# A change to a kernel

A Trainium2 kernel in raw Bass. Each change is traced through the code before it is run; then its result is given, and at the end why.

## The inputs

From the reference program:

~~~python
D_MODEL = 1024
BATCH = 1
SEQ = 512
DEPTH = 2
GRID_W = 64
CTX_LEN = 256
HEAD_DIM = 64
D_MIX = D_MODEL
A_HEADS = D_MIX // (2 * HEAD_DIM)
A_DIM = A_HEADS * HEAD_DIM
B_Q_HEADS = D_MIX // (2 * HEAD_DIM)
B_KV_HEADS = max(1, B_Q_HEADS // 4)
B_Q_DIM = B_Q_HEADS * HEAD_DIM
B_KV_DIM = B_KV_HEADS * HEAD_DIM
C_HEADS = D_MIX // HEAD_DIM
C_DIM = C_HEADS * HEAD_DIM
EVEN_SPLITS = (3 * A_DIM, A_DIM, A_HEADS, A_HEADS, A_HEADS, A_HEADS, B_Q_DIM, B_KV_DIM, B_KV_DIM)
IN_EVEN = sum(EVEN_SPLITS)
IN_ODD = 3 * C_DIM
SHORT_CONV = 3
DELTA_CHUNK = 64
Q_BLOCK = 128
NA_ROWS_MAX = 8
NA_COLS = 16
ROPE_THETA = 10000.0
N_EXPERTS = 16
EXPERT_FF = D_MODEL
EC_CAPACITY = 2
N_EVEN = (DEPTH + 1) // 2
N_ODD = DEPTH // 2
EPS = 1e-6
F32 = jnp.float32
kernel_name = 'hybrid_deltanet_gqa_natten_ecmoe_dit'
~~~

The reference program's inputs, by name, type and shape:

~~~text
x: float32 [1, 512, 1024]
c: float32 [1, 1024]
ctx: float32 [1, 256, 1024]
c_ctx: float32 [1024]
ada_w: float32 [2, 1024, 6144]
ada_b: float32 [2, 6144]
ln1_g: float32 [2, 1024]
ln2_g: float32 [2, 1024]
even_w_in: float32 [1, 1024, 2848]
even_conv_w: float32 [1, 3, 1536]
even_a_log: float32 [1, 2, 8]
even_dt_bias: float32 [1, 2, 8]
even_out_norm_g: float32 [1, 64]
even_q_norm_g: float32 [1, 64]
even_k_norm_g: float32 [1, 64]
even_w_out: float32 [1, 1024, 1024]
odd_w_in: float32 [1, 1024, 3072]
odd_rpb: float32 [1, 16, 15, 31]
odd_w_out: float32 [1, 1024, 1024]
router_w: float32 [2, 1024, 16]
expert_w_gate: float32 [2, 16, 1024, 1024]
expert_w_up: float32 [2, 16, 1024, 1024]
expert_w_down: float32 [2, 16, 1024, 1024]
final_norm_g: float32 [1024]
~~~

## The kernel

This version passes the check below. Parts that the changes do not touch are left out, as marked.

~~~python
from contextlib import ExitStack
import numpy as np
import concourse.bass as bass
from concourse import mybir
from concourse.alu_op_type import AluOpType as ALU
ACT = mybir.ActivationFunctionType
AX = mybir.AxisListType.X
F32 = mybir.dt.float32
P = 128
D = 1024
KT = D // P
CTX, LAT = 256, 512
TOK = CTX + LAT
CT, LT = CTX // P, LAT // P
NT = CT + LT
HD = 64
# ... lines 17 to 25 left out
AK = 2 * AH * HD
CONV_TILES = 3 * AH * HD // P
# ... lines 28 to 56 left out
        first = np.clip(qc - 8, 0, 48)
# ... lines 58 to 97 left out
    def __init__(self, eng, sem):
        self.eng, self.sem, self.count = eng, sem, 0
# ... lines 100 to 109 left out
def bc(ap, shape):
    return ap.broadcast_to(shape)
def build(nc, t, out):
    ctx = ExitStack()
    with ctx:
        def sb(name, words):
            return ctx.enter_context(nc.sbuf_tensor(name + "_sb", [P, words], F32))
        def sem(name):
            return ctx.enter_context(nc.semaphore(name))
        ps = ctx.enter_context(nc.psum_tensor("ps", [P, 8, 512], F32))
        hs = sb("h", NT * D)
        H = hs[:, :].rearrange("p (t d) -> p t d", t=NT)
        ring_t = sb("ring", RING * D)
        ring = ring_t[:, :].rearrange("p (u n) -> p u n", u=RING)
        base_t = sb("base", 321)
        IDENT, ONES, SLOT, PIDX = base_t[:, 0:P], base_t[:, P:2 * P], base_t[:, 256:320], base_t[:, 320:321]
# ... lines 126 to 141 left out
        def region(first, words, pattern=None, **kw):
            assert first + words <= WORK, (first, words, WORK)
            ap = work[:, first:first + words]
            return ap.rearrange(pattern, **kw) if pattern else ap
        gb_rows = nc.dram_tensor("gb_rows", [32, TOK], F32, kind="Internal").ap()
# ... lines 147 to 149 left out
        attn_rows = nc.dram_tensor("attn_rows", [2 * NT, P, AH * P], F32, kind="Internal").ap()
# ... lines 151 to 307 left out
        GB = region(15040, NT * 32, "p (t d w h) -> p t d w h", t=NT, d=2, w=2)
# ... lines 309 to 311 left out
        EG, EK, EGL, GLAST = small(3), small(4), small(5), small(6)
# ... lines 313 to 328 left out
        YC = H
# ... lines 330 to 402 left out
        def v4(ap):
            return ap.rearrange("p (t d h) -> p t d h", t=NT, d=2)
# ... lines 405 to 613 left out
        XS = region(16200, 2 * XW, "p (b n) -> p b n", b=2)
        CV = region(16200 + 2 * XW, 2 * XW, "p (b n) -> p b n", b=2)
        CC = region(7168, 3 * TOK, "p (b n) -> p b n", b=3)
        QKVT = region(20900, NT * 3 * 512, "p (t n) -> p t n", t=NT)
        cv_zero, cv_x, cv_c, cv_s, cv_tr, cv_outd, cv_outa, cv_xc = (sem(n) for n in (
            "cv_zero", "cv_x", "cv_c", "cv_s", "cv_tr", "cv_outd", "cv_outa", "cv_step"))
        def conv_pe(pe):
            def back(c):
# ... lines 622 to 626 left out
                for tt in range(NT):
                    bank, col = (b, (tt - CT) * P) if tt >= CT else (b + 1, tt * P)
                    tr = pe.transpose(ps[:, bank, col:col + P], CC[:, c % 3, tt * P:(tt + 1) * P], IDENT)
# ... lines 630 to 667 left out
        def conv_dve(dve):
# ... lines 669 to 671 left out
            for g in (0, 1 + CTX, XW - 1):
                last = nc.vector.memset(XS[:, :, g:g + 1], 0.0)
            last.then_inc(cv_zero, 1)
            for c in range(CONV_TILES + 2):
                if c < CONV_TILES:
                    dve.wait_ge(cv_x, c + 1)
                    if c >= 2:
                        dve.wait_ge(cv_s, c - 1)
                    y, x, n = CV[:, c % 2, 0:XW - 2], XS[:, c % 2, :], XW - 2
                    step(nc.vector.tensor_scalar(y, x[:, 0:n], CW[:, c, 0:1], None, ALU.mult))
                    step(nc.vector.scalar_tensor_tensor(y, x[:, 1:n + 1], CW[:, c, 1:2], y, ALU.mult, ALU.add))
                    nc.vector.scalar_tensor_tensor(y, x[:, 2:n + 2], CW[:, c, 2:3], y, ALU.mult, ALU.add).then_inc(cv_c, 1)
                if c >= 2:
                    m = c - 2
# ... lines 686 to 718 stand in the diff
        GT_, V32_, G64_, VAB_ = range(4)
        def lp(stage, g, t_, d=1):
# ... lines 721 to 742 stand in the diff
            act.wait_ge(cv_outa, CONV_TILES)
# ... lines 744 to 758 stand in the diff
            step(nc.vector.tensor_scalar(r[:, :, 0, :], r[:, :, 0, :], HD ** -0.5, None, ALU.mult))
            nc.vector.memset(S.rearrange("p d q n -> p (d q n)"), 0.0)
            for tt in range(NT):
                x = QKVT[:, tt, 0:AK].rearrange("p (h d) -> p h d", d=HD)
                nc.vector.tensor_tensor(x, x, bc(DSS[:, 2, tt * 16:tt * 16 + 16].unsqueeze(2), [P, 16, HD]),
                                        ALU.mult).then_inc(dn_qk, 1)
            return step
        def qtr(tt):
            return QKVT[:, tt, 0:512].rearrange("p (q n) -> p q n", q=4)
# ... lines 768 to 800 stand in the diff
                    for h in range(8):
# ... lines 802 to 808 stand in the diff
                n = 2 * g + t_
                pe.wait_ge(dn_la, lv(GT_, g, t_))
                pe.wait_ge(dn_ld, lv(GT_, g, t_))
                for d in range(2):
# ... lines 813 to 822 left out
                mm.then_inc(dn_lp, 1)
            for t_ in range(2):
                n = 2 * g + t_
                pe.wait_ge(dn_la, lv(V32_, g, t_))
                pe.wait_ge(dn_ld, lv(V32_, g, t_))
                pe.wait_ge(dn_wd, g + 1)
                pe.wait_ge(dn_v, 3 * g + 3)
# ... lines 830 to 837 stand in the diff
                n = 2 * g + t_
                for d in range(2):
# ... lines 840 to 851 stand in the diff
            tt, d = ORDER[i]
            if i >= 2:
                pe.wait_ge(dn_cd, cd("s", i - 2))
                pe.wait_ge(dn_ok, i - 1)
            for q in range(4):
                mm = pe.matmul(ps[:, i % 2, q * P:(q + 1) * P], KTR[:, tt, q, :], S[:, d, q, :], start=True, stop=True)
            mm.then_inc(dn_cp, 1)
            for q in range(4):
# ... lines 860 to 867 stand in the diff
                pe.wait_ge(dn_cd, cd("rr", i))
                if i >= 1:
                    pe.wait_ge(dn_cd, cd("vn", i - 1))
                for h in range(8):
                    mm = pe.matmul(ps[:, 4, h * HD:(h + 1) * HD], WX[:, w_slot(tt, d), h, :], RR[:, h, :],
                                   start=True, stop=True)
                mm.then_inc(dn_cp, 1)
                if i + 1 < hi:
                    chunk_first_pe(pe, i + 1)
                pe.wait_ge(dn_cd, cd("vn", i))
                pe.wait_ge(dn_ktl, i + 1)
                if i >= 1:
                    pe.wait_ge(dn_cd, cd("s", i - 1))
                for q in range(4):
                    mm = pe.matmul(ps[:, 5, q * P:(q + 1) * P],
                                   KTL[:, i % 2, 2 * q:2 * q + 2, :].rearrange("p h n -> p (h n)"),
                                   VN[:, 2 * q:2 * q + 2, :].rearrange("p h n -> p (h n)"), start=True, stop=True)
# ... lines 885 to 1004 stand in the diff
            tt, d = ORDER[i]
            v = QKVT[:, tt, AK:AK + 512].rearrange("p (h n) -> p h n", h=8)
            dve.wait_ge(dn_cp, cp("ks", i))
            step(nc.vector.tensor_tensor(RR, ps[:, i % 2, :].rearrange("p (h n) -> p h n", h=8), col(v4(EG)[:, tt, d, :]),
                                         ALU.mult))
            last = nc.vector.tensor_tensor(RR, v, RR, ALU.subtract)
            if d == 1:
# ... lines 1012 to 1110 stand in the diff
            sp.dma_start(AMASK, t["masks"].rearrange("p (d n) -> p d n", d=2)).then_inc(dn_masks, 16)
# ... lines 1112 to 1142 stand in the diff
        og_sq, og_ss, og_rt, og_ok, yt_tr, yt_ok, yt_oka, h_back, op_mm, op_ok, op_x = (sem(n) for n in (
            "og_sq", "og_ss", "og_rt", "og_ok", "yt_tr", "yt_ok", "yt_oka", "h_back", "op_mm", "op_ok", "op_x"))
        OJ = region(6400, 1024, "p (b n) -> p b n", b=2)
        OSS = region(7424, 3 * 48, "p (w n) -> p w n", w=3)
        YT = region(0, KT * TOK, "p (k t) -> p k t", k=KT)
        PROD = region(16200, 4 * 512, "p (b n) -> p b n", b=4)
        def gated_act(act):
            for tt in range(NT):
                if tt == 0:
                    act.wait_ge(dn_ok, len(ORDER))
                if tt >= 2:
                    act.wait_ge(og_ss, tt - 1)
                nc.scalar.activation(OJ[:, tt % 2, :], YC[:, tt, 0:512], ACT.Square).then_inc(og_sq, 1)
# ... lines 1156 to 1170 left out
        def yt_pe(pe):
            pe.wait_ge(og_ok, NT)
            for k in range(KT):
# ... lines 1174 to 1176 left out
                for tt in range(NT):
                    bank, col = (2 * (k % 2) + 1, tt * P) if tt < CT else (2 * (k % 2), (tt - CT) * P)
                    tr = pe.transpose(ps[:, bank, col:col + P], YC[:, tt, k * P:(k + 1) * P], IDENT)
# ... lines 1180 to 1223 left out
        XP = region(6144, 1024, "p (k s) -> p k s", k=KT)
        XSC = region(7168, 512, "p (k s) -> p k s", k=KT)
        HID, HIDC = region(7680, D), region(8704, 512)
# ... lines 1227 to 1231 left out
        LG, AFF = (region(28800 + 96 * i, 96, "p (t e) -> p t e", t=NT) for i in range(2))
        MX = region(29088, 24, "p (w t) -> p w t", w=4)
        XG, XGC = region(13312, D), region(14336, D)
# ... lines 1235 to 1238 left out
        PICKF = region(29768, 2 * CAP_L)
        PICKU = region(29896, CAP_L).bitcast(mybir.dt.uint32)
        TOKL, TOKC = (region(29960 + 8 * i, 8).bitcast(mybir.dt.uint32) for i in range(2))
        WSL, WSC = region(29976, 8), region(29984, 8)
        TOKH, TOKX = (region(29992 + NE * i, NE).bitcast(mybir.dt.uint32) for i in range(2))
        AFFC = region(30040, CT * 48, "p (t e) -> p t e", t=CT)
# ... lines 1245 to 1289 left out
        def pick_dve(dve, l, step):
# ... lines 1291 to 1314 left out
            for r in range(CAP_L // 8):
# ... lines 1316 to 1318 left out
                last = nc.vector.max_index(pick, top, row)
# ... lines 1320 to 1322 left out
            if l == 0:
# ... lines 1324 to 1328 left out
                for n in range(2):
                    to = PICKF[C0:C0 + NE, (2 + n) * CAP_C:(3 + n) * CAP_C]
# ... lines 1331 to 1347 left out
        def rows_sync(sp, l):
            for n, i in enumerate(tiles_of(l)):
                sp.wait_ge(op_x, OP0 * l + 2 * n + 2)
                to = hc_rows[i * P:(i + 1) * P, :] if i < CT else hl_rows[(i - CT) * P:(i - CT + 1) * P, :]
# ... lines 1352 to 1370 left out
        def moe_pe(pe, l, u0):
            def product(p, m, lat_src, ctx_src, bank, bank_c):
                for k in range(KT):
                    us = []
                    for e in range(2):
# ... lines 1376 to 1384 stand in the diff
                    if l == 0:
                        for e in range(2):
                            for n in range(2):
                                g = 32 * (2 * e + n)
# ... lines 1389 to 1397 left out
            def turn_tokens(p):
                pe.wait_ge(mp["got"], 32 * p + 32 if l == 0 else 32 * NPAIR + 16 * p + 16)
                for k in range(KT):
                    tr = pe.transpose(ps[:, k // 4, k % 4 * P:(k % 4 + 1) * P], XG[:, cols(k)], IDENT)
                tr.then_inc(mp["x_mm"], 1)
                if l == 0:
                    for k in range(KT):
                        tr = pe.transpose(ps[:, 4, k * 64:(k + 1) * 64], XGC[0:64, cols(k)], IDENT[0:64, 0:64])
                    tr.then_inc(mp["x_mm"], 1)
            def pair(p):
# ... lines 1408 to 1419 left out
                for half in range(2):
                    pe.wait_ge(mp["hid"], hidden(l, p, half))
                    for k in range(4 * half, 4 * half + 4):
                        tr = pe.transpose(ps[:, 2 + half, k % 4 * P:(k % 4 + 1) * P], HID[:, cols(k)], IDENT)
                    tr.then_inc(mp["ht_mm"], 1)
                if l == 0:
                    pe.wait_ge(mp["hid"], hidden(l, p, 2))
                    for k in range(4):
                        tr = pe.transpose(ps[:, 5, k * P:(k + 1) * P], HIDC[:, cols(k)], IDENT)
# ... lines 1429 to 1992 left out
~~~

## The check

Each version is built for the chip and then run in the instruction-level simulator with its race detector on. The run must end, and the outputs must be finite and agree with the reference within bounds. A version can fail by a data race, a semaphore race, a deadlock, NaN or inf, wrong values, a read of memory that it has not written, or a refusal by the build. The simulator fills memory that was never written with NaN and refuses most reads of bytes that still belong to an earlier tile.

## Change 1, to the kernel above

~~~diff
--- before.py
+++ after.py
@@ -686,33 +686,44 @@
                     dve.wait_ge(cv_tr, m + 1)
                     nc.vector.tensor_copy(QKVT[:, CT:NT, m * P:(m + 1) * P],
                                           ps[:, 4 + 2 * (m % 2), :].rearrange("p (t n) -> p t n", n=P)).then_inc(cv_outd, 1)
-        GROUPS = [(0, 1), (2, 3), (4, 5)]
+        GROUPS = [(0, 1), (2, 5), (3, 4)]
         PREP = [(tt, d) for pair in GROUPS for tt in pair for d in range(2)]
         ORDER = [(0, 0), (1, 1), (1, 0), (0, 1), (2, 0), (5, 1), (3, 0), (4, 1), (4, 0), (3, 1), (5, 0), (2, 1)]
+        RUNS = [(0, 4), (4, 6), (6, 12)]
         FIRST = 4
         def heads(first, n=P):
             return region(first, 8 * n, "p (h n) -> p h n", h=8)
-        RM = region(0, 4096, "p (s h n) -> p s h n", s=4, h=8)
-        EB = region(4096, 3 * 1024, "p (b h n) -> p b h n", b=3, h=8)
+        WX = ring_t[:, :].rearrange("p (s h n) -> p s h n", s=8, h=8)
+        RMS = [region(0, 4096, "p (s h n) -> p s h n", s=4, h=8), WX[:, 4:8]]
+        GT = region(19288, 1024, "p (t n) -> p t n", t=2)
+        EBS = [heads(4096), heads(5120), heads(6144), heads(19288)]
         VLO = region(7168, 1024, "p (m n) -> p m n", m=32)
         NB = region(8192, 1024, "p (c r) -> p c r", c=32)
-        T64 = region(8192, 1024, "p (t h n) -> p t h n", t=2, h=8)
+        T64S = [H[:, 0:2, 0:512].rearrange("p t (h n) -> p t h n", h=8)] + [
+            region(first, 1024, "p (t h n) -> p t h n", t=2, h=8) for first in (4096, 8192)]
         WB = region(9216, 1024, "p (i c) -> p i c", i=32)
         VUP = region(10240, 1024, "p (m n) -> p m n", m=32)
         OUTER = region(11264, 256)
         AMASK = region(11520, 256, "p (d n) -> p d n", d=2)
         KTR = region(16200, NT * 512, "p (t q n) -> p t q n", t=NT, q=4)
-        GT = region(19272, 1024, "p (t n) -> p t n", t=2)
         S = region(30504, 1024, "p (d q n) -> p d q n", d=2, q=4)
         DO = heads(31528, HD)
-        ATB = region(0, 2048, "p (b h n) -> p b h n", b=2, h=8)
-        RR, VN = heads(2048, HD), heads(2560, HD)
-        KTL = region(3072, 1024, "p (b h n) -> p b h n", b=2, h=8)
-        WX = ring_t[:, :].rearrange("p (s h n) -> p s h n", s=8, h=8)
-        DJ = region(0, 2048, "p (b n) -> p b n", b=2)
-        DSS = region(2048, 96 * 3, "p (w n) -> p w n", w=3)
+        ATB = region(5120, 2048, "p (b h n) -> p b h n", b=2, h=8)
+        RR, VN = heads(7168, HD), heads(7680, HD)
+        KTL = region(10240, 1024, "p (b h n) -> p b h n", b=2, h=8)
+        DSS = region(20312, 96 * 3, "p (w n) -> p w n", w=3)
+        def DJ(tt):
+            return H[:, 2 + 2 * (tt % 2):4 + 2 * (tt % 2), 0:512]
+        def RM(g):
+            return RMS[g % 2]
+        def EB(n):
+            return EBS[n % 4]
+        def attn(i, h):
+            if i < FIRST:
+                return H[:, 2 + 2 * (i % 2) + h // 4, h % 4 * P:(h % 4 + 1) * P]
+            return ATB[:, i % 2, h, :]
         dn_sq, dn_ss, dn_rt, dn_qk, dn_zero, dn_masks, dn_step = (sem("dn_" + n) for n in "sq ss rt qk zero masks step".split())
-        dn_grow, dn_spill = ([sem(f"dn_{n}{b}") for b in range(3)] for n in ("grow", "spill"))
+        dn_grow, dn_spill = ([sem(f"dn_{n}{b}") for b in range(4)] for n in ("grow", "spill"))
         dn_back = [sem(f"dn_back{b}") for b in range(2)]
         (dn_e, dn_rb, dn_t, dn_kt, dn_qt, dn_rm, dn_eye, dn_v, dn_wd, dn_lp, dn_la, dn_ld, dn_cp, dn_cd, dn_ktl, dn_ok) = (
             sem("dn_" + n) for n in "e rb t kt qt rm eye v wd lp la ld cp cd ktl ok".split())
@@ -721,22 +732,28 @@
             return 12 * g + ((t_ + 1, 2 + t_ + 1)[stage] if stage < G64_ else 4 * (stage - 1) + 2 * t_ + d + 1)
         def lv(stage, g, t_):
             return 8 * g + 2 * stage + t_ + 1
+        def first_of(i):
+            return i in [lo for lo, _ in RUNS]
         def last_of(i):
-            return i in (FIRST - 1, 11)
+            return i + 1 in [hi for _, hi in RUNS]
         def cp(what, i):
-            first = 5 * i if i in (0, FIRST) else 5 * i - 2
+            first = 5 * i if first_of(i) else 5 * i - 2
             return {"ks": first + 1, "qs": first + 2, "x": 5 * i + 3, "sm": 5 * i + (4 if last_of(i) else 6),
                     "av": 5 * i + (5 if last_of(i) else 7)}[what]
         def cd(what, i):
-            return {"rr": 3 * i + 1 if i in (0, FIRST) else 3 * i, "vn": 3 * i + 2,
+            return {"rr": 3 * i + 1 if first_of(i) else 3 * i, "vn": 3 * i + 2,
                     "s": 3 * i + (3 if last_of(i) else 4)}[what]
         def w_slots(g):
             return 4 if g == 2 else 0
         def w_slot(tt, d):
-            g = tt // 2
-            return w_slots(g) + 2 * (tt % 2) + d
-        def g64(s):
-            return H[:, 2 + s, 0:512].rearrange("p (h n) -> p h n", h=8)
+            g = [tt in pair for pair in GROUPS].index(True)
+            return w_slots(g) + 2 * GROUPS[g].index(tt) + d
+        def g64(g, s):
+            if g < 2 or s < 2:
+                at = H[:, (2 if g < 2 else 3) + s, 0:512]
+            else:
+                at = region(4096 + 512 * (s - 2), 512)
+            return at.rearrange("p (h n) -> p h n", h=8)
         def dnorm_act(act):
             act.wait_ge(cv_tr, CONV_TILES)
             act.wait_ge(cv_outd, CONV_TILES)
@@ -744,15 +761,15 @@
             for tt in range(NT):
                 if tt >= 2:
                     act.wait_ge(dn_ss, tt - 1)
-                nc.scalar.activation(DJ[:, tt % 2, :], QKVT[:, tt, 0:AK], ACT.Square).then_inc(dn_sq, 1)
+                nc.scalar.activation(DJ(tt), QKVT[:, tt, 0:AK].rearrange("p (w n) -> p w n", w=2), ACT.Square).then_inc(dn_sq, 1)
             act.wait_ge(dn_ss, NT)
             nc.scalar.activation(DSS[:, 1, :], DSS[:, 0, :], ACT.Sqrt, bias=EPSC).then_inc(dn_rt, 1)
         def dnorm_dve(dve):
             step = Chain(dve, dn_step)
             for tt in range(NT):
                 dve.wait_ge(dn_sq, tt + 1)
-                nc.vector.tensor_reduce(DSS[:, 0, tt * 16:tt * 16 + 16], DJ[:, tt % 2, :].rearrange(
-                    "p (h d) -> p h d", d=HD), AX, ALU.add).then_inc(dn_ss, 1)
+                nc.vector.tensor_reduce(DSS[:, 0, tt * 16:tt * 16 + 16].rearrange("p (w h) -> p w h", w=2),
+                                        DJ(tt).rearrange("p w (h d) -> p w h d", d=HD), AX, ALU.add).then_inc(dn_ss, 1)
             dve.wait_ge(dn_rt, 1)
             r = DSS[:, 2, :].rearrange("p (t w h) -> p t w h", t=NT, w=2)
             step(nc.vector.reciprocal(DSS[:, 2, :], DSS[:, 1, :]))
@@ -768,33 +785,42 @@
         def kq_both(tt, rows, q):
             k, qq = KTR[rows, tt, q, :], qtr(tt)[rows, q, :]
             return bass.AP(k.tensor, k.offset, [k.ap[0], [qq.offset - k.offset, 2], [1, P]])
-        def gram_view(w):
-            g = ps[:, 2:6, :].rearrange("p (e b) (x w n) -> p (b x) e w n", e=2, x=2, w=2)
+        def gram_bank(t_, h):
+            return 4 - 4 * t_ + 2 * (h % 2) + h // 4
+        def gram_view(t_, w):
+            g = ps[:, 4 - 4 * t_:8 - 4 * t_, :].rearrange("p (e b) (x w n) -> p (b x) e w n", e=2, x=2, w=2)
             return g[:, :, :, w, :]
         def prep_pe(pe, g):
+            if g == 0:
+                pe.wait_ge(dn_qk, NT)
+                pe.wait_ge(cv_outd, CONV_TILES)
+                pe.wait_ge(cv_outa, CONV_TILES)
+            elif g == 2:
+                pe.wait_ge(dn_ok, FIRST)
             for t_, tt in enumerate(GROUPS[g]):
-                n = 2 * g + t_
-                if n == 0:
-                    pe.wait_ge(dn_qk, NT)
-                    pe.wait_ge(cv_outd, CONV_TILES)
-                    pe.wait_ge(cv_outa, CONV_TILES)
-                else:
-                    pe.wait_ge(dn_kt, n)
-                    pe.wait_ge(dn_qt, n)
-                    pe.wait_ge(dn_rm, 4 * n)
+                if g == 1:
+                    pe.wait_ge(dn_rm, 4 * (t_ + 1))
                 for c in range(8):
-                    tr = pe.transpose(ps[:, 3 - c // 4, c % 4 * P:(c % 4 + 1) * P], QKVT[:, tt, c * P:(c + 1) * P], IDENT)
+                    bank = gram_bank(t_, 0) + (1 if c < 4 else 0)
+                    tr = pe.transpose(ps[:, bank, c % 4 * P:(c % 4 + 1) * P], QKVT[:, tt, c * P:(c + 1) * P], IDENT)
                 tr.then_inc(dn_t, 1)
-                pe.wait_ge(dn_kt, n + 1)
-                pe.wait_ge(dn_qt, n + 1)
+            for t_, tt in enumerate(GROUPS[g]):
+                pe.wait_ge(dn_kt, 2 * g + t_ + 1)
+                pe.wait_ge(dn_qt, 2 * g + t_ + 1)
                 for h in range(8):
                     r = slice(64 * (h % 2), 64 * (h % 2) + 64)
-                    mm = pe.matmul(ps[:, 2 + 2 * (h % 2) + h // 4, h // 2 % 2 * 256:h // 2 % 2 * 256 + 256],
-                                   KTR[r, tt, h // 2, :], kq_both(tt, r, h // 2), start=True, stop=True)
+                    o = h // 2 % 2 * 256
+                    mm = pe.matmul(ps[:, gram_bank(t_, h), o:o + 256], KTR[r, tt, h // 2, :], kq_both(tt, r, h // 2),
+                                   start=True, stop=True)
                 mm.then_inc(dn_t, 1)
-        LBANK = [(6, 7), (0, 1)]
+        LBANK = [(4, 5), (6, 7)]
         def levels_pe(pe, g):
+            rm, t64 = RM(g), T64S[g]
             pe.wait_ge(dn_v, 3 * g + 2)
+            if g < 2:
+                pe.wait_ge(dn_rm, 8 * (g + 1) + 4)
+            else:
+                pe.wait_ge(dn_ok, RUNS[1][1])
             for t_ in range(2):
                 for d in range(2):
                     s = 2 * t_ + d
@@ -802,7 +828,7 @@
                         for b in range(2):
                             a, c = slice(64 * b, 64 * b + 32), slice(64 * b + 32, 64 * b + 64)
                             o = d * 256 + h * 32
-                            mm = pe.matmul(ps[c, LBANK[t_][b], o:o + 32], RM[a, s, h, c], VLO[a, 8 * s + h, :],
+                            mm = pe.matmul(ps[c, LBANK[t_][b], o:o + 32], rm[a, s, h, c], VLO[a, 8 * s + h, :],
                                            start=True, stop=True)
                 mm.then_inc(dn_lp, 1)
             for t_ in range(2):
@@ -830,8 +856,8 @@
                 for d in range(2):
                     s = 2 * t_ + d
                     for h in range(8):
-                        low = T64[0:64, t_, h, :] if d == 0 else WX[0:64, w_slots(g) + s, h, 0:64]
-                        mm = pe.matmul(ps[64:128, LBANK[t_][d], h * 64:h * 64 + 64], RM[0:64, s, h, 64:128], low,
+                        low = t64[0:64, t_, h, :] if d == 0 else WX[0:64, w_slots(g) + s, h, 0:64]
+                        mm = pe.matmul(ps[64:128, LBANK[t_][d], h * 64:h * 64 + 64], rm[0:64, s, h, 64:128], low,
                                        start=True, stop=True)
                     mm.then_inc(dn_lp, 1)
             for t_ in range(2):
@@ -840,12 +866,12 @@
                     s = 2 * t_ + d
                     pe.wait_ge((dn_la, dn_ld)[d], lv(G64_, g, t_))
                     for h in range(8):
-                        gg = g64(s)[64:128, h, :]
+                        gg = g64(g, s)[64:128, h, :]
                         if d == 0:
                             mm = pe.matmul(ps[0:64, LBANK[t_][d], h * 64:h * 64 + 64], gg,
                                            WX[64:128, w_slots(g) + s, h, 64:128], start=True, stop=True)
                         else:
-                            mm = pe.matmul(ps[64:128, LBANK[t_][d], h * 64:h * 64 + 64], T64[64:128, t_, h, :], gg,
+                            mm = pe.matmul(ps[64:128, LBANK[t_][d], h * 64:h * 64 + 64], t64[64:128, t_, h, :], gg,
                                            start=True, stop=True)
                     mm.then_inc(dn_lp, 1)
         def chunk_first_pe(pe, i):
@@ -860,8 +886,11 @@
                 mm = pe.matmul(ps[:, 2 + i % 2, q * P:(q + 1) * P], qtr(tt)[:, q, :], S[:, d, q, :], start=True, stop=True)
             mm.then_inc(dn_cp, 1)
         def chunks_pe(pe, lo, hi):
-            pe.wait_ge(dn_la, lv(VAB_, 0 if lo == 0 else 2, 1))
-            pe.wait_ge(dn_ld, lv(VAB_, 0 if lo == 0 else 2, 1))
+            g = RUNS.index((lo, hi))
+            pe.wait_ge(dn_la, lv(VAB_, g, 1))
+            pe.wait_ge(dn_ld, lv(VAB_, g, 1))
+            if g < 2:
+                pe.wait_ge(dn_rm, 8 * (g + 2))
             chunk_first_pe(pe, lo)
             for i in range(lo, hi):
                 tt, d = ORDER[i]
@@ -885,120 +914,144 @@
                 mm.then_inc(dn_cp, 1)
                 pe.wait_ge(dn_back[i % 2], 16 * (i // 2 + 1))
                 for h in range(8):
-                    mm = pe.matmul(ps[:, 6 + i % 2, h * HD:(h + 1) * HD], ATB[:, i % 2, h, :], VN[:, h, :],
+                    mm = pe.matmul(ps[:, 6 + i % 2, h * HD:(h + 1) * HD], attn(i, h), VN[:, h, :],
                                    start=True, stop=True)
                 mm.then_inc(dn_cp, 1)
         def dn_pe(pe):
             prep_pe(pe, 0)
+            prep_pe(pe, 1)
             levels_pe(pe, 0)
-            chunks_pe(pe, 0, FIRST)
-            pe.wait_ge(dn_ok, FIRST)
-            for g in range(1, 3):
-                prep_pe(pe, g)
-                levels_pe(pe, g)
-            chunks_pe(pe, FIRST, 12)
+            chunks_pe(pe, *RUNS[0])
+            prep_pe(pe, 2)
+            levels_pe(pe, 1)
+            chunks_pe(pe, *RUNS[1])
+            levels_pe(pe, 2)
+            chunks_pe(pe, *RUNS[2])
         def decay_act(act, n):
             tt, d = PREP[n]
-            e = EB[:, n % 3]
-            act.wait_ge(dn_grow[n % 3], 16 * (n // 3 + 1))
+            e = EB(n)
+            act.wait_ge(dn_grow[n % 4], 16 * (n // 4 + 1))
             for h in range(8):
                 last = nc.scalar.activation(e[:, h, :], e[:, h, :], ACT.Abs, bias=GB[:, tt, d, 0, h:h + 1], scale=-1.0)
             last.then_inc(dn_e, 1)
             act.wait_ge(dn_e, 2 * n + 1)
             nc.scalar.activation(e, e, ACT.Exp, scale=-1.0).then_inc(dn_e, 1)
-        def keys_act(act, n):
-            tt = GROUPS[n // 2][n % 2]
-            act.wait_ge(dn_t, 2 * n + 1)
-            nc.scalar.copy(KTR[:, tt].rearrange("p q n -> p (q n)"), ps[:, 2, :]).then_inc(dn_kt, 1)
+        def turned_act(act, n):
+            g, t_ = n // 2, n % 2
+            tt = GROUPS[g][t_]
+            act.wait_ge(dn_t, 4 * g + t_ + 1)
+            nc.scalar.copy(KTR[:, tt].rearrange("p q n -> p (q n)"), ps[:, gram_bank(t_, 0), :]).then_inc(dn_kt, 1)
+            nc.scalar.copy(QKVT[:, tt, 0:512], ps[:, gram_bank(t_, 0) + 1, :]).then_inc(dn_qt, 1)
         def pair_psum(rows, bank, d):
             return ps[rows, bank, d * 256:d * 256 + 256].rearrange("p (h n) -> p h n", h=8)
         def diag(v, s):
             return v.rearrange("p (t d h) n -> p d t h n", t=2, d=2)[:, s]
         def levels_act(act, g):
+            t64 = T64S[g]
             act.wait_ge(dn_v, 3 * g + 2)
+            if g == 1:
+                act.wait_ge(dn_spill[0], 16 * 3)
             w = WX[:, w_slots(g):w_slots(g) + 4].rearrange("p (t d) h n -> p d t h n", d=2)
             for b in range(2):
                 r = slice(32 * b, 32 * b + 32)
-                nc.scalar.copy(T64[r, :, :, 32 * b:32 * b + 32], diag(VLO, 0)[r])
+                nc.scalar.copy(t64[r, :, :, 32 * b:32 * b + 32], diag(VLO, 0)[r])
                 r = slice(64 + 32 * b, 96 + 32 * b)
-                nc.scalar.copy(T64[r, :, :, 32 * b:32 * b + 32], diag(VUP, 1)[r])
+                nc.scalar.copy(t64[r, :, :, 32 * b:32 * b + 32], diag(VUP, 1)[r])
+            if g < 2:
+                act.wait_ge(dn_spill[3], 16 * (g + 2))
             for t_ in range(2):
                 act.wait_ge(dn_lp, lp(GT_, g, t_))
                 nc.scalar.activation(GT[32:64, t_, :], ps[32:64, LBANK[t_][0], :], ACT.Copy, scale=-1.0).then_inc(dn_la, 1)
             for t_ in range(2):
                 act.wait_ge(dn_lp, lp(V32_, g, t_))
                 nc.scalar.copy(w[0:32, 0, t_, :, 32:64], pair_psum(slice(0, 32), LBANK[t_][0], 0))
-                nc.scalar.copy(T64[32:64, t_, :, 0:32], pair_psum(slice(32, 64), LBANK[t_][0], 0))
+                nc.scalar.copy(t64[32:64, t_, :, 0:32], pair_psum(slice(32, 64), LBANK[t_][0], 0))
                 nc.scalar.copy(w[32:64, 1, t_, :, 0:32], pair_psum(slice(32, 64), LBANK[t_][0], 1)).then_inc(dn_la, 1)
             for t_ in range(2):
                 act.wait_ge(dn_lp, lp(G64_, g, t_, 0))
-                nc.scalar.activation(g64(2 * t_)[64:128].rearrange("p h n -> p (h n)"), ps[64:128, LBANK[t_][0], :],
+                nc.scalar.activation(g64(g, 2 * t_)[64:128].rearrange("p h n -> p (h n)"), ps[64:128, LBANK[t_][0], :],
                                      ACT.Copy, scale=-1.0).then_inc(dn_la, 1)
             for t_ in range(2):
                 act.wait_ge(dn_lp, lp(VAB_, g, t_, 0))
                 nc.scalar.copy(w[0:64, 0, t_, :, 64:128],
                                ps[0:64, LBANK[t_][0], :].rearrange("p (h n) -> p h n", h=8)).then_inc(dn_la, 1)
         def dn_act(act):
-            for g in range(3):
-                decay_act(act, 4 * g)
-                decay_act(act, 4 * g + 1)
-                keys_act(act, 2 * g)
-                decay_act(act, 4 * g + 2)
-                keys_act(act, 2 * g + 1)
-                decay_act(act, 4 * g + 3)
-                levels_act(act, g)
+            decay_act(act, 0)
+            decay_act(act, 1)
+            turned_act(act, 0)
+            turned_act(act, 1)
+            decay_act(act, 2)
+            decay_act(act, 3)
+            turned_act(act, 2)
+            turned_act(act, 3)
+            for n in range(4, 8):
+                decay_act(act, n)
+            levels_act(act, 0)
+            for n in range(8, 12):
+                decay_act(act, n)
+            turned_act(act, 4)
+            turned_act(act, 5)
+            levels_act(act, 1)
+            levels_act(act, 2)
         def prep_dve(dve, g):
-            for t_, tt in enumerate(GROUPS[g]):
-                n = 2 * g + t_
-                dve.wait_ge(dn_t, 2 * n + 1)
-                nc.vector.tensor_copy(QKVT[:, tt, 0:512], ps[:, 3, :]).then_inc(dn_qt, 1)
-                dve.wait_ge(dn_t, 2 * n + 2)
+            for t_ in range(2):
+                dve.wait_ge(dn_t, 4 * g + t_ + 3)
                 for d in range(2):
-                    m = 2 * n + d
+                    m = 4 * g + 2 * t_ + d
                     dve.wait_ge(dn_rb, 2 * m + 1)
-                    r = RM[:, m % 4].rearrange("p (b e) n -> p b e n", e=2)
-                    nc.vector.tensor_tensor(r, gram_view(0), r, ALU.mult).then_inc(dn_rm, 1)
+                    r = RM(g)[:, m % 4].rearrange("p (b e) n -> p b e n", e=2)
+                    nc.vector.tensor_tensor(r, gram_view(t_, 0), r, ALU.mult).then_inc(dn_rm, 1)
                     dve.wait_ge(dn_rb, 2 * m + 2)
-                    e = EB[:, m % 3].rearrange("p (b e) n -> p b e n", e=2)
-                    nc.vector.tensor_tensor(e, gram_view(1), e, ALU.mult).then_inc(dn_rm, 1)
-        def invert_dve(dve, g, step):
-            dve.wait_ge(dn_rm, 8 * (g + 1))
-            dve.wait_ge(dn_eye, 2 * (g + 1))
-            for b in range(4):
-                r = slice(32 * b, 32 * b + 32)
-                blocks = RM[r, :, :, 32 * b:32 * b + 32].rearrange("p s h c -> p c (s h)")
-                last = nc.vector.transpose(NB[r], blocks)
-            step(last)
-            for j in range(31):
-                k = 31 - j
-                o = OUTER[:, 0:k * (j + 1)].rearrange("p (i c) -> p i c", i=k)
-                step(nc.vector.tensor_tensor(o, bc(NB[:, j + 1:32, j:j + 1], [P, k, j + 1]),
-                                             bc(WB[:, j:j + 1, 0:j + 1], [P, k, j + 1]), ALU.mult))
-                step(nc.vector.tensor_tensor(WB[:, j + 1:32, 0:j + 1], WB[:, j + 1:32, 0:j + 1], o, ALU.subtract))
-            nc.vector.transpose(VLO.rearrange("p m c -> p c m"), WB.rearrange("p i c -> p c i")).then_inc(dn_v, 1)
-            nc.vector.transpose(VUP.rearrange("p m i -> p i m"), WB).then_inc(dn_v, 1)
-            nc.vector.memset(T64[0:32, :, :, 32:64], 0.0)
-            nc.vector.memset(T64[96:128, :, :, 0:32], 0.0).then_inc(dn_v, 1)
-        def levels_dve(dve, g):
+                    e = EB(m).rearrange("p (b e) n -> p b e n", e=2)
+                    nc.vector.tensor_tensor(e, gram_view(t_, 1), e, ALU.mult).then_inc(dn_rm, 1)
+        class Inverse:
+            def __init__(self, dve, g, step):
+                self.g, self.step, self.done = g, step, 0
+                dve.wait_ge(dn_rm, 8 * (g + 1))
+                dve.wait_ge(dn_eye, 2 * (g + 1))
+                for b in range(4):
+                    r = slice(32 * b, 32 * b + 32)
+                    blocks = RM(g)[r, :, :, 32 * b:32 * b + 32].rearrange("p s h c -> p c (s h)")
+                    last = nc.vector.transpose(NB[r], blocks)
+                step(last)
+            def steps(self, count):
+                for j in range(self.done, min(self.done + count, 31)):
+                    k = 31 - j
+                    o = OUTER[:, 0:k * (j + 1)].rearrange("p (i c) -> p i c", i=k)
+                    self.step(nc.vector.tensor_tensor(o, bc(NB[:, j + 1:32, j:j + 1], [P, k, j + 1]),
+                                                      bc(WB[:, j:j + 1, 0:j + 1], [P, k, j + 1]), ALU.mult))
+                    self.step(nc.vector.tensor_tensor(WB[:, j + 1:32, 0:j + 1], WB[:, j + 1:32, 0:j + 1], o, ALU.subtract))
+                    self.done = j + 1
+            def end(self):
+                self.steps(31)
+                nc.vector.transpose(VLO.rearrange("p m c -> p c m"), WB.rearrange("p i c -> p c i")).then_inc(dn_v, 1)
+                nc.vector.transpose(VUP.rearrange("p m i -> p i m"), WB).then_inc(dn_v, 1)
+        def levels_zero_dve(dve, g):
+            if g == 1:
+                dve.wait_ge(dn_spill[0], 16 * 3)
+            nc.vector.memset(T64S[g][0:32, :, :, 32:64], 0.0)
+            nc.vector.memset(T64S[g][96:128, :, :, 0:32], 0.0).then_inc(dn_v, 1)
+        def levels_dve(dve, g, stage):
+            t64 = T64S[g]
             w = WX[:, w_slots(g):w_slots(g) + 4].rearrange("p (t d) h n -> p d t h n", d=2)
+            if stage == GT_ and g < 2:
+                dve.wait_ge(dn_spill[3], 16 * (g + 2))
             for t_ in range(2):
-                dve.wait_ge(dn_lp, lp(GT_, g, t_))
-                nc.vector.tensor_scalar(GT[96:128, t_, :], ps[96:128, LBANK[t_][1], :], -1.0, None, ALU.mult) \
-                    .then_inc(dn_ld, 1)
-            for t_ in range(2):
-                dve.wait_ge(dn_lp, lp(V32_, g, t_))
-                nc.vector.tensor_copy(w[64:96, 0, t_, :, 96:128], pair_psum(slice(64, 96), LBANK[t_][1], 0))
-                nc.vector.tensor_copy(T64[64:96, t_, :, 32:64], pair_psum(slice(64, 96), LBANK[t_][1], 1))
-                nc.vector.tensor_copy(w[96:128, 1, t_, :, 64:96], pair_psum(slice(96, 128), LBANK[t_][1], 1)) \
-                    .then_inc(dn_ld, 1)
-            for t_ in range(2):
-                dve.wait_ge(dn_lp, lp(G64_, g, t_, 1))
-                nc.vector.tensor_scalar(g64(2 * t_ + 1)[64:128].rearrange("p h n -> p (h n)"), ps[64:128, LBANK[t_][1], :],
-                                        -1.0, None, ALU.mult).then_inc(dn_ld, 1)
-            for t_ in range(2):
-                dve.wait_ge(dn_lp, lp(VAB_, g, t_, 1))
-                nc.vector.tensor_copy(w[64:128, 1, t_, :, 0:64],
-                                      ps[64:128, LBANK[t_][1], :].rearrange("p (h n) -> p h n", h=8)).then_inc(dn_ld, 1)
+                dve.wait_ge(dn_lp, lp(stage, g, t_))
+                if stage == GT_:
+                    nc.vector.tensor_scalar(GT[96:128, t_, :], ps[96:128, LBANK[t_][1], :], -1.0, None, ALU.mult) \
+                        .then_inc(dn_ld, 1)
+                elif stage == V32_:
+                    nc.vector.tensor_copy(w[64:96, 0, t_, :, 96:128], pair_psum(slice(64, 96), LBANK[t_][1], 0))
+                    nc.vector.tensor_copy(t64[64:96, t_, :, 32:64], pair_psum(slice(64, 96), LBANK[t_][1], 1))
+                    nc.vector.tensor_copy(w[96:128, 1, t_, :, 64:96], pair_psum(slice(96, 128), LBANK[t_][1], 1)) \
+                        .then_inc(dn_ld, 1)
+                elif stage == G64_:
+                    nc.vector.tensor_scalar(g64(g, 2 * t_ + 1)[64:128].rearrange("p h n -> p (h n)"),
+                                            ps[64:128, LBANK[t_][1], :], -1.0, None, ALU.mult).then_inc(dn_ld, 1)
+                else:
+                    nc.vector.tensor_copy(w[64:128, 1, t_, :, 0:64],
+                                          ps[64:128, LBANK[t_][1], :].rearrange("p (h n) -> p h n", h=8)).then_inc(dn_ld, 1)
         def col(v):
             return bc(v.unsqueeze(2), [P, 8, HD])
         def chunk_rest_dve(dve, i, step):
@@ -1012,99 +1065,131 @@
                 step(last)
                 last = nc.vector.tensor_tensor(RR, RR, col(GB[:, tt, d, 1, :]), ALU.mult)
             last.then_inc(dn_cd, 1)
-        def chunks_dve(dve, lo, hi, step):
-            if lo > 0:
-                dve.wait_ge(dn_la, lv(VAB_, 2, 1))
+        def chunk_new_dve(dve, i, step):
+            tt, d = ORDER[i]
+            dve.wait_ge(dn_cp, cp("x", i))
+            x = ps[:, 4, :].rearrange("p (h n) -> p h n", h=8)
+            if d == 0:
+                nc.vector.tensor_tensor(VN, x, col(GB[:, tt, d, 1, :]), ALU.mult).then_inc(dn_cd, 1)
+            else:
+                nc.vector.tensor_copy(VN, x).then_inc(dn_cd, 1)
+            dve.wait_ge(dn_cp, cp("qs", i))
+            s8 = S[:, d].rearrange("p q (r n) -> p (q r) n", r=2)
+            step(nc.vector.tensor_tensor(s8, s8, col(v4(EGL)[:, tt, d, :]), ALU.mult))
+        def chunk_end_dve(dve, i, step):
+            tt, d = ORDER[i]
+            dve.wait_ge(dn_cp, cp("sm", i))
+            for par in range(2):
+                r = slice(64 * par, 64 * par + 64)
+                last = nc.vector.tensor_tensor(S[r, d, :, r], S[r, d, :, r],
+                                               ps[r, 5, :].rearrange("p (q n) -> p q n", q=4)[:, :, r], ALU.add)
+            last.then_inc(dn_cd, 1)
+            step(nc.vector.tensor_tensor(DO, ps[:, 2 + i % 2, :].rearrange("p (h n) -> p h n", h=8),
+                                         col(v4(EG)[:, tt, d, :]), ALU.mult))
+            dve.wait_ge(dn_cp, cp("av", i))
+            o = YC[:, tt, 0:512]
+            flat = DO.rearrange("p h n -> p (h n)")
+            if tt not in [a for a, _ in ORDER[:i]]:
+                nc.vector.tensor_tensor(o, ps[:, 6 + i % 2, :], flat, ALU.add).then_inc(dn_ok, 1)
+            else:
+                step(nc.vector.tensor_tensor(flat, ps[:, 6 + i % 2, :], flat, ALU.add))
+                nc.vector.tensor_tensor(o, flat, o, ALU.add).then_inc(dn_ok, 1)
+        def chunks_dve(dve, run, step, inverse, between):
+            lo, hi = RUNS[run]
+            dve.wait_ge(dn_la, lv(VAB_, run, 1))
             chunk_rest_dve(dve, lo, step)
             for i in range(lo, hi):
-                tt, d = ORDER[i]
-                dve.wait_ge(dn_cp, cp("x", i))
-                x = ps[:, 4, :].rearrange("p (h n) -> p h n", h=8)
-                if d == 0:
-                    nc.vector.tensor_tensor(VN, x, col(GB[:, tt, d, 1, :]), ALU.mult).then_inc(dn_cd, 1)
-                else:
-                    nc.vector.tensor_copy(VN, x).then_inc(dn_cd, 1)
-                dve.wait_ge(dn_cp, cp("qs", i))
-                s8 = S[:, d].rearrange("p q (r n) -> p (q r) n", r=2)
-                step(nc.vector.tensor_tensor(s8, s8, col(v4(EGL)[:, tt, d, :]), ALU.mult))
+                inverse.steps(between)
+                chunk_new_dve(dve, i, step)
                 if i + 1 < hi:
                     chunk_rest_dve(dve, i + 1, step)
-                dve.wait_ge(dn_cp, cp("sm", i))
-                for par in range(2):
-                    r = slice(64 * par, 64 * par + 64)
-                    last = nc.vector.tensor_tensor(S[r, d, :, r], S[r, d, :, r],
-                                                   ps[r, 5, :].rearrange("p (q n) -> p q n", q=4)[:, :, r], ALU.add)
-                last.then_inc(dn_cd, 1)
-                step(nc.vector.tensor_tensor(DO, ps[:, 2 + i % 2, :].rearrange("p (h n) -> p h n", h=8),
-                                             col(v4(EG)[:, tt, d, :]), ALU.mult))
-                dve.wait_ge(dn_cp, cp("av", i))
-                o = YC[:, tt, 0:512]
-                flat = DO.rearrange("p h n -> p (h n)")
-                if tt not in [a for a, _ in ORDER[:i]]:
-                    nc.vector.tensor_tensor(o, ps[:, 6 + i % 2, :], flat, ALU.add).then_inc(dn_ok, 1)
-                else:
-                    step(nc.vector.tensor_tensor(flat, ps[:, 6 + i % 2, :], flat, ALU.add))
-                    nc.vector.tensor_tensor(o, flat, o, ALU.add).then_inc(dn_ok, 1)
+                inverse.steps(between)
+                chunk_end_dve(dve, i, step)
         def dn_dve(dve, step):
-            for g in range(3):
-                prep_dve(dve, g)
-                invert_dve(dve, g, step)
-                levels_dve(dve, g)
-                if g == 0:
-                    chunks_dve(dve, 0, FIRST, step)
-            chunks_dve(dve, FIRST, 12, step)
+            prep_dve(dve, 0)
+            inverse = Inverse(dve, 0, step)
+            inverse.end()
+            for g in range(2):
+                prep_dve(dve, g + 1)
+                levels_zero_dve(dve, g)
+                inverse = Inverse(dve, g + 1, step)
+                for stage in range(4):
+                    inverse.steps(5)
+                    levels_dve(dve, g, stage)
+                chunks_dve(dve, g, step, inverse, 1 if g == 0 else 2)
+                inverse.end()
+            levels_zero_dve(dve, 2)
+            for stage in range(4):
+                levels_dve(dve, 2, stage)
+            chunks_dve(dve, 2, step, inverse, 0)
         def eye_pool(pool, g):
             if g > 0:
-                pool.wait_ge(dn_v, 3 * g)
+                pool.wait_ge(dn_v, 3 * g - 1)
             nc.gpsimd.memset(WB.rearrange("p i c -> p (i c)"), 0.0).then_inc(dn_eye, 1)
             pool.wait_ge(dn_eye, 2 * g + 1)
             flat = WB.rearrange("p i c -> p (i c)")
             first = flat[:, 0:32]
             nc.gpsimd.memset(bass.AP(first.tensor, first.offset, [first.ap[0], [33, 32]]), 1.0).then_inc(dn_eye, 1)
-        def prep_pool(pool, g):
-            for n in range(4 * g, 4 * g + 4):
-                tt, d = PREP[n]
-                e = EB[:, n % 3]
-                pool.wait_ge(dn_e, 2 * n + 2)
-                nc.gpsimd.tensor_tensor(RM[:, n % 4], e, bc(GB[:, tt, d, 1, :].unsqueeze(2), [P, 8, P]), ALU.mult) \
-                    .then_inc(dn_rb, 1)
-                pool.wait_ge(dn_rb, 2 * n + 1)
-                nc.gpsimd.tensor_tensor(e, e, bc(AMASK[:, d, :].unsqueeze(1), [P, 8, P]), ALU.mult).then_inc(dn_rb, 1)
+        def prep_pool(pool, n):
+            tt, d = PREP[n]
+            e = EB(n)
+            pool.wait_ge(dn_e, 2 * n + 2)
+            nc.gpsimd.tensor_tensor(RM(n // 4)[:, n % 4], e, bc(GB[:, tt, d, 1, :].unsqueeze(2), [P, 8, P]), ALU.mult) \
+                .then_inc(dn_rb, 1)
+            pool.wait_ge(dn_rb, 2 * n + 1)
+            nc.gpsimd.tensor_tensor(e, e, bc(AMASK[:, d, :].unsqueeze(1), [P, 8, P]), ALU.mult).then_inc(dn_rb, 1)
         def levels_pool(pool, g):
             pool.wait_ge(dn_v, 3 * g + 2)
+            pool.wait_ge(dn_zero, g // 2 + 1)
+            pool.wait_ge(dn_eye, 2 * min(g + 2, 3))
             w = WX[:, w_slots(g):w_slots(g) + 4].rearrange("p (t d) h n -> p d t h n", d=2)
             for b in range(4):
                 r = slice(32 * b, 32 * b + 32)
                 for d in range(2):
                     last = nc.gpsimd.tensor_copy(w[r, d, :, :, 32 * b:32 * b + 32], diag((VUP, VLO)[d], d)[r])
             last.then_inc(dn_wd, 1)
-        def chunks_pool(pool, lo, hi):
-            for i in range(lo, hi):
-                tt, d = ORDER[i]
-                if i == lo:
-                    pool.wait_ge(dn_la, lv(VAB_, 0 if lo == 0 else 2, 1))
-                    pool.wait_ge(dn_ld, lv(VAB_, 0 if lo == 0 else 2, 1))
-                if i >= 2:
-                    pool.wait_ge(dn_cp, cp("sm", i - 2))
-                k = QKVT[:, tt, 512:1024].rearrange("p (h n) -> p h n", h=8)
-                nc.gpsimd.tensor_tensor(KTL[:, i % 2], k, col(v4(EK)[:, tt, d, :]), ALU.mult).then_inc(dn_ktl, 1)
+        def keys_pool(pool, i):
+            tt, d = ORDER[i]
+            if first_of(i):
+                g = [lo for lo, _ in RUNS].index(i)
+                pool.wait_ge(dn_la, lv(VAB_, g, 1))
+                pool.wait_ge(dn_ld, lv(VAB_, g, 1))
+            if i >= 2:
+                pool.wait_ge(dn_cp, cp("sm", i - 2))
+            k = QKVT[:, tt, 512:1024].rearrange("p (h n) -> p h n", h=8)
+            nc.gpsimd.tensor_tensor(KTL[:, i % 2], k, col(v4(EK)[:, tt, d, :]), ALU.mult).then_inc(dn_ktl, 1)
+        def zero_pool(first):
+            nc.gpsimd.memset(ring_t[:, first * 1024:(first + 4) * 1024], 0.0).then_inc(dn_zero, 1)
         def dn_pool(pool):
             pool.wait_ge(w_free, U_CONV + CONV_TILES)
-            pool.wait_ge(dn_qk, NT)
-            nc.gpsimd.memset(ring_t[:, :], 0.0).then_inc(dn_zero, 1)
             pool.wait_ge(dn_masks, 16)
-            for g in range(3):
-                if g == 1:
-                    pool.wait_ge(dn_ok, FIRST)
-                if g == 2:
-                    pool.wait_ge(dn_la, lv(VAB_, 1, 1))
-                    pool.wait_ge(dn_ld, lv(VAB_, 1, 1))
-                eye_pool(pool, g)
-                prep_pool(pool, g)
-                levels_pool(pool, g)
-                if g == 0:
-                    chunks_pool(pool, 0, FIRST)
-            chunks_pool(pool, FIRST, 12)
+            for n in range(4):
+                prep_pool(pool, n)
+            pool.wait_ge(cv_tr, CONV_TILES)
+            eye_pool(pool, 0)
+            zero_pool(0)
+            for n in range(4, 8):
+                prep_pool(pool, n)
+            eye_pool(pool, 1)
+            levels_pool(pool, 0)
+            keys_pool(pool, 0)
+            keys_pool(pool, 1)
+            pool.wait_ge(dn_lp, lp(G64_, 0, 1, 1))
+            prep_pool(pool, 8)
+            keys_pool(pool, 2)
+            prep_pool(pool, 9)
+            keys_pool(pool, 3)
+            prep_pool(pool, 10)
+            prep_pool(pool, 11)
+            eye_pool(pool, 2)
+            levels_pool(pool, 1)
+            keys_pool(pool, 4)
+            keys_pool(pool, 5)
+            pool.wait_ge(dn_lp, lp(G64_, 1, 1, 1))
+            zero_pool(4)
+            levels_pool(pool, 2)
+            for i in range(6, 12):
+                keys_pool(pool, i)
         def dn_sync(sp):
             sp.wait_ge(w_free, U_CONV + CONV_TILES)
             sp.wait_ge(gq_pv, ITEMS)
@@ -1112,31 +1197,36 @@
             sp.wait_ge(g_rows, 16)
             def decay(n):
                 tt, d = PREP[n]
-                sp.dma_start(EB[:, n % 3], gb_rows[16 * d:16 * d + 8, tt * P:(tt + 1) * P].partition_broadcast(P)) \
-                    .then_inc(dn_grow[n % 3], 16)
+                if n == 11:
+                    sp.wait_ge(dn_lp, lp(V32_, 0, 1))
+                sp.dma_start(EB(n), gb_rows[16 * d:16 * d + 8, tt * P:(tt + 1) * P].partition_broadcast(P)) \
+                    .then_inc(dn_grow[n % 4], 16)
             def spill(n):
                 sp.wait_ge(dn_rm, 2 * n + 2)
-                sp.dma_start(attn_rows[n], EB[:, n % 3].rearrange("p h n -> p (h n)")).then_inc(dn_spill[n % 3], 16)
-                sp.wait_ge(dn_spill[n % 3], 16 * (n // 3 + 1))
-                if n + 3 < 12:
-                    decay(n + 3)
+                sp.dma_start(attn_rows[n], EB(n).rearrange("p h n -> p (h n)")).then_inc(dn_spill[n % 4], 16)
+                sp.wait_ge(dn_spill[n % 4], 16 * (n // 4 + 1))
+                if n + 4 < 12:
+                    decay(n + 4)
             def back(i):
                 if i >= 2:
                     sp.wait_ge(dn_cp, cp("av", i - 2))
-                sp.dma_start(ATB[:, i % 2].rearrange("p h n -> p (h n)"), attn_rows[PREP.index(ORDER[i])]) \
+                to = ATB[:, i % 2].rearrange("p h n -> p (h n)").rearrange("p (t n) -> p t n", t=2)
+                if i < FIRST:
+                    to = H[:, 2 + 2 * (i % 2):4 + 2 * (i % 2), 0:512]
+                sp.dma_start(to, attn_rows[PREP.index(ORDER[i])].rearrange("p (t n) -> p t n", t=2)) \
                     .then_inc(dn_back[i % 2], 16)
-            for n in range(3):
+            for n in range(4):
+                if n == 3:
+                    sp.wait_ge(cv_s, CONV_TILES)
                 decay(n)
-            for n in range(4):
+            for n in range(8):
                 spill(n)
             sp.wait_ge(dn_la, lv(VAB_, 0, 1))
             sp.wait_ge(dn_ld, lv(VAB_, 0, 1))
             for i in range(FIRST):
                 back(i)
-            for n in range(4, 12):
+            for n in range(8, 12):
                 spill(n)
-            sp.wait_ge(dn_la, lv(VAB_, 2, 1))
-            sp.wait_ge(dn_ld, lv(VAB_, 2, 1))
             for i in range(FIRST, 12):
                 back(i)
             sp.wait_ge(dn_cp, cp("x", 11))
@@ -1376,9 +1466,11 @@
                         rows, land = place(k // 2 * 2 + e)
                         pe.wait_ge(land, 16 * (u0 // RING + 3 * (NPAIR * l + p) + m + 1))
                         us.append(rows[:, k % 2, :])
+                    wide = 32 if l == 0 else 64
                     for n in range(2):
-                        for e in range(2):
-                            mm = pe.matmul(ps[64 * e:64 * e + 64, bank + n, :], lat_src[:, k, 64 * e:64 * e + 64],
+                        for g in range(0, P, wide):
+                            e = g // 64
+                            mm = pe.matmul(ps[g:g + wide, bank + n, :], lat_src[:, k, g:g + wide],
                                            us[e][:, n * 512:(n + 1) * 512], start=(k == 0), stop=(k == KT - 1))
                             if l == 1 and n == 1 and k % 2 == 1:
                                 mm.then_inc(mp["x_free"], 1)
~~~

### Trace

1. The hunks in the diff's order.
 - Delta setup: GROUPS becomes (0,1),(2,5),(3,4); RUNS is (0,4),(4,6),(6,12). RM has two homes (work 0..4096, and WX slots 4..7). EB has four buffers (4096, 5120, 6144, 19288). T64, GT, ATB, RR, VN, KTL, DSS and DJ move, some into H. `dn_grow` and `dn_spill` have four semaphores.
 - `first_of`, `last_of`, `w_slot`, `g64`: chunk counts and addresses by run and group.
 - `dnorm`: squares go to H tiles 2..5.
 - PE: both tiles are turned before the grams, in banks 4..7 (t_=0) and 0..3 (t_=1); LBANK is (4,5),(6,7); `dn_pe` has a new order.
 - ACT: `turned_act` copies keys and queries; new order.
 - DVE: `Inverse` is split into steps that interleave with levels and chunks.
 - Pool: finer order, with `zero_pool` in two halves.
 - SP: four-deep decay and spill; early `back` goes into H.
 - MoE: latent matmuls are 32 wide when l == 0.

2. Counts. PE gives 5 `dn_cp` per chunk. For i=4 (first): ks 21, qs 22, x 23, next ks 24, qs 25, sm 26, av 27. For i=5 (last): x 28, sm 29, av 30. The formulas give `5*5+4` = 29 and 30, and i=6 starts at 31. `cd`: rr(4)=13, vn 14, rr(5)=15, s(4)=16, vn(5)=17, s(5)=18, rr(6)=19. These agree. `dn_v` goes 2 (end 0), 3 (zero 0), 5, 6, 8, 9, matching `3*g+2` and `3*g+3`.

3. PSUM. Do the levels overwrite grams still being read? Levels use banks 4..7 only. `pe.wait_ge(dn_rm, 8 * (g + 1) + 4)` is 12 for g=0, which covers n=4 and 5, the readers of banks 4..7. Chunks use all banks and wait for 16. For g=1 the waits are 20 and 24. `prep_pe(2)` waits `dn_ok` 4, and `levels_pe(2)` waits `dn_ok` 6. In `prep_pe(1)`, tile t_ waits for `dn_rm` 4 and then 8. No conflict follows from these lines.

4. EB and GT share 19288..20312. GT(0) waits `dn_spill[3]` 32 (n=3 and 7 stored). `decay(11)` waits `lp(V32_, 0, 1)` = 4, after PE has read GT(0). GT(1) waits 48. EB0 is reused as T64S[1]; both ACT and DVE wait `dn_spill[0]` 48, the n=8 store. ATB covers EB1 and EB2, and `back(4)` follows spills 8..11, each awaited. CV ends at or before 19288 if XW is 771 or 772; its definition is left out.

5. VLO shared with RR/VN, and VUP with KTL. RR(0) is written after `cp("ks",0)`, and PE passes `dn_wd` and VAB first. `inverse.end()` for g=1 follows `chunk_end_dve(3)`, which waits av 3, after sm 3. Keys wait VAB of their own run. WB: `eye_pool` waits `3 * g - 1`, both transposes done. NB becomes T64S[2] only after `dn_v` 8. Closed.

6. H. DJ uses tiles 2..5, then g64(0), then attn for i<4, then g64(1), then YC. `back(0)` waits VAB 0 on both engines. g64(1) follows `dn_lp` increments that PE gives after its chunk 3 matmuls. YC tiles 2 and 5 are written in run 1, after VAB 1. g64(2) takes tiles 3 and 4, unwritten by YC until i=6. T64S[0] in tiles 0 and 1 is finished before chunk 0 stores. Older readers of H are left out.

7. Deadlock? PE `prep_pe(1)` needs `dn_rm` 8; DVE `prep_dve(0)` needs Pool n=0..3 and the grams of group 0. Pool n=4..7 needs ACT decays that follow `turned_act` 3, hence `dn_t` 6, which PE gives once `dn_rm` is 8. `levels_act(0)` needs spill 7, hence `dn_rm` 16, given by `prep_dve(1)` before DVE reaches the levels. `decay(11)` needs V32 of group 0, which needs no later SP work. Pool n=8 and 9 before keys 2 and 3 need ACT decays after `levels_act(0)`, whose grow loads were issued early. `Inverse(2)` needs `dn_eye` 6; `eye_pool(2)` waits `dn_v` 5 from end(1), earlier on DVE. No cycle.

8. WX slots 4..7: RM(1) lives there, then W(2). `zero_pool(4)` follows `pool.wait_ge(dn_lp, lp(G64_, 1, 1, 1))` = 20, the last PE read of RM(1); the DVE transposes of RM(1) into NB are older. The reads are safe. What orders the memset before the new writers? Its increment is `dn_zero` 2, and the only printed wait for it is in `levels_pool`: `pool.wait_ge(dn_zero, g // 2 + 1)`.

9. Other writers of those slots are ACT and DVE at V32 of group 2: `nc.scalar.copy(w[0:32, 0, t_, :, 32:64], ...)` and `nc.vector.tensor_copy(w[64:96, 0, t_, :, 96:128], ...)`, with w = WX slots 4..7. They wait `lp(V32_, 2, t_)`. Tracing back: PE V32 waits `dn_la`/`dn_ld` of GT(2); those wait PE GT(2), which waits `dn_v` 8 and `dn_ok` 6. `dn_ok` 6 comes from DVE chunk 5, needing `dn_ktl` 6 from `keys_pool(5)`. Pool's order is `keys_pool(5)`, then the wait, then `zero_pool(4)`. So the latest Pool increment in the chain precedes the memset.

10. Can another path supply the order? `dn_wd` 3 comes after the zero, but PE waits for it only in the next loop, beside `lv(V32_, g, t_)`, when the V32 copies are already under way. `dn_v` 8 comes from DVE, whose `Inverse(2)` needs `dn_eye` 6, older than the zero. `dn_back` for 4 and 5 comes from SP spills that need `dn_rm` 24, also older. `dn_ktl` 7 is not needed before VAB 2. Lines 813 to 822 are left out; they lie inside the V32 loop over d, and the visible wait for `dn_wd` comes only after it.

11. Compare group 0: `zero_pool(0)` precedes Pool n=4..7, and the levels wait for `dn_spill[3]` 32, which rests on their `dn_rb`. In the old code the whole ring was cleared before every prep. Group 2 has lost any such later Pool increment. The Trainium skill's overview says that engines run in parallel and synchronise only through semaphores, so the memset and the V32 copies are concurrent accesses to the same bytes. In time the memset probably ends first, since two chunks run meanwhile; that is no order.

12. MoE: with l == 0, g runs 0, 32, 64, 96 and e = g//64 is 0, 0, 1, 1. Each matmul owns one quadrant, where it starts at k == 0. The PSUM page of the Trainium skill says that a starting matmul clears the bits only of the quadrants it writes, so they stay independent. For l == 1, g is 0 and 64 with the same increments as before.

13. Counts, banks, shared buffers and cycles close. The remaining fault is `zero_pool(4)` against the ACT and DVE V32 writes of group 2 in WX slots 4..7, with no semaphore path between them in the printed lines. Values would likely survive, so the race detector is expected to report it first, as a data race.

Verdict before the run: it fails with a data race (chance of passing: 25 in 100).

### Result

The version failed with a data race.

~~~text
RaceCondition: Single-core race (core 0)
WRITE(ring_sb) without proper synchronization with prior op WRITE(ring_sb) which is Pool instruction #63, but this WRITE is only synchronized with Pool instructions through #62.
Prior Instruction I-14645 :  PL Memset wait:S[dn_lp]>=20 out=[dt.float32@ring_sb_set+4096:[[8192, 128], [1, 4096]]] mode=Const constant=0  update:S[dn_zero]++1
Current Instruction I-11791 : DVE TensorCopy wait:S[dn_lp]>=27 out=[dt.float32@ring_sb_set+528480:[[8192, 32], [128, 8], [1, 32]]] in=[dt.float32@ps_set+264704:[[4096, 32], [1, 256]]] 
~~~

## Trying a fix

Steps 8 to 11 found this. I-14645, Pool #63, is `zero_pool(4)` (`dn_lp` 20); I-11791 is DVE's group 2 V32 copy (`dn_lp` 27), ordered only through #62. A `dn_zero` 2 wait at the start of PE's group 2 levels orders both the ACT and DVE copies.

~~~diff
--- before.py
+++ after.py
@@ -822,4 +822,5 @@
             else:
                 pe.wait_ge(dn_ok, RUNS[1][1])
+                pe.wait_ge(dn_zero, 2)
             for t_ in range(2):
                 for d in range(2):
~~~

Every group 2 `dn_lp` increment now follows the memset, so the V32 copies on ACT and DVE inherit the order. Pool reaches `zero_pool(4)` after `keys_pool(5)` and `dn_lp` 20, neither needing `levels_pe(2)`, so no cycle arises. No increment count or space changes. Group 0 already has its order through `dn_rm` 12. The main risk is a second fault behind this one, likely in a buffer whose older readers are left out. Chance of passing: 80 in 100.

The patched version passed the check.

The pass confirms that this one order was missing, and bears out the forecast that no cycle arises; the patched version was not run on a chip. It cures the fault, and group 0 does have its order through `dn_rm` 12. It gives up the overlap of the memset with PE's group 2 GT matmuls, which do not touch those slots. ACT and DVE waits just before their V32 copies would also serve.

## Why change 1 failed

The deciding rule is the Trainium skill's: engines synchronise only through semaphores, and unsynchronised access to the same memory is a real hazard. Before the change, Pool cleared the whole ring ahead of every `prep_pool`, so `dn_rb`, through `dn_rm` and `dn_v`, put the clear before all the level copies. A late memset on a chip would erase inverse blocks; whether timing hides it is not run.

The trace in hindsight. Steps 8 to 11 decided it, and they hold; the run bears them out. The ACT copies named in step 9 are not in the message, but the patched version covers them too, since they wait for the same PE increments.

Step 4 rested on an unprinted XW, step 6 left the older readers of H open, and step 10 relied on left-out lines inside the V32 loop. The patched version, with one added wait, meets no failure from any of them in the check. The remark that values would likely survive is not run. No second fault showed.

To carry over. When one early clear of a buffer is split and a part is moved later on its engine, check that every access to that part which must come after the clear, a read or a write, is ordered after it, by a wait of its own or through a chain of waits that reaches back to the clear's own increment or to that of a later compute instruction or explicit drain of that engine (on the clearing engine itself an explicit drain serves too). A chain that reaches back only to an earlier instruction of the clearing engine does not order the clear.
